# A change to a kernel

A Trainium2 kernel in Tile for eight cores. Each change is traced through the code before it is run; then its result is given, and at the end why.

## The inputs

From the reference program:

~~~python
D_MODEL = 1024
BATCH = 1
SEQ = 128
DEPTH = 2
DEC_BATCH = 1
DEC_SEQ = 1024
PAST_LEN = 128
GRID_W = 64
EPS = 1e-6
D_A = 512
SHORT_K = 3
EMB_DIM = 33
FILT_ORDER = 64
DECAY_TARGET = 1e-2
FAST_DECAY_PCT = 0.3
SLOW_DECAY_PCT = 1.5
MIN_DECAY = math.log(DECAY_TARGET) / SLOW_DECAY_PCT
MAX_DECAY = math.log(DECAY_TARGET) / FAST_DECAY_PCT
N_HEADS_B = 8
Q_RANK = 256
KV_RANK = 256
NOPE_DIM = 64
ROPE_DIM = 32
V_DIM = 64
ROPE_BASE = 10000.0
D_B = N_HEADS_B * V_DIM
QK_DIM = NOPE_DIM + ROPE_DIM
ATTN_SCALE = 1.0 / math.sqrt(QK_DIM)
Q_BLOCK = 128
D_C = 1024
N_GROUPS_C = 8
G_C = D_C // N_GROUPS_C
N_EVEN = (DEPTH + 1) // 2
N_ODD = DEPTH // 2
IN_E = 4 * D_A + Q_RANK + KV_RANK + ROPE_DIM + D_B
SPLIT_E = [3 * D_A, 4 * D_A, 4 * D_A + Q_RANK, 4 * D_A + Q_RANK + KV_RANK, 4 * D_A + Q_RANK + KV_RANK + ROPE_DIM]
kernel_name = 'hybrid_hyena_mla_fnet_prefix_step'
~~~

The reference program's inputs, by name, type and shape, before any split over the cores:

~~~text
x_prompt: bfloat16 [1, 128, 1024]
x_sample: bfloat16 [1, 1024, 1024]
c: bfloat16 [1, 1024]
cache_ckv: bfloat16 [1, 1, 128, 256]
cache_krope: bfloat16 [1, 1, 128, 32]
c_ctx: bfloat16 [1024]
norm_g: bfloat16 [2, 1024]
w_mod: bfloat16 [2, 1024, 3072]
b_mod: bfloat16 [2, 3072]
w_in_e: bfloat16 [1, 1024, 3104]
conv_w: bfloat16 [1, 3, 1536]
conv_b: bfloat16 [1, 1536]
filt_w1: bfloat16 [1, 33, 64]
filt_b1: bfloat16 [1, 64]
filt_w2: bfloat16 [1, 64, 64]
filt_b2: bfloat16 [1, 64]
filt_w3: bfloat16 [1, 64, 1024]
hyena_skip: bfloat16 [1, 512]
q_norm_g: bfloat16 [1, 256]
kv_norm_g: bfloat16 [1, 256]
w_uq: bfloat16 [1, 256, 768]
w_ukv: bfloat16 [1, 256, 1024]
w_out_e: bfloat16 [1, 1024, 1024]
w_in_o: bfloat16 [1, 1024, 2048]
fnet_w: bfloat16 [1, 8, 128, 128]
w_out_o: bfloat16 [1, 1024, 1024]
final_g: bfloat16 [1024]
~~~

## The kernel

This version passes the check below. Parts that the changes do not touch are left out, as marked.

~~~python
import math
import numpy as np
from concourse import mybir
import concourse.bass as bass
BF = mybir.dt.bfloat16
FH = mybir.dt.float16
F32 = mybir.dt.float32
ALU = mybir.AluOpType
ACT = mybir.ActivationFunctionType
AX = mybir.AxisListType
GROUPS = [list(range(8))]
EPS = 1e-6
SCALE = 1.0 / math.sqrt(96.0)
TWO_PI = 2.0 * math.pi
MESH = ("core_a", "core_b", "hbm")
def input_shard_spec():
    return {
        "x_sample": (None, MESH, None),
        "x_prompt": (None, MESH, None),
        "w_mod": (None, None, MESH),
        "b_mod": (None, MESH),
        "w_uq": (None, None, MESH),
        "w_ukv": (None, None, MESH),
        "fnet_w": (None, MESH, None, None),
    }
def perm128():
    p = np.arange(128)
    return 2 * (p % 64) + p // 64
def perm1024():
    return (128 * np.arange(8)[:, None] + perm128()[None, :]).reshape(-1)
# ... lines 31 to 48 left out
    def put(name, arr):
        arr = np.asarray(arr, dtype=np.float64)
        full = np.zeros((128, arr.shape[1]))
        full[: arr.shape[0]] = arr
        off[name] = (sum(a.shape[1] for a in cols), arr.shape[1])
        cols.append(full)
# ... lines 55 to 76 left out
    sg = np.array([-1.0, 1.0])[None, None, :, None]
# ... lines 78 to 111 left out
def kernel(tc, ins, outs):
    nc = tc.nc
    ins = {k: v[tuple(slice(None) for _ in v.shape)] for k, v in ins.items()}
    T = const_tables()
    off = T["off"]
    d_dct = nc.inline_tensor(T["dct"], name="k_dct")
    d_fseq = nc.inline_tensor(T["fseq"], name="k_fseq")
    d_blob = nc.inline_tensor(T["blob"], name="k_blob")
    d_ident = nc.inline_tensor(T["ident"], name="k_ident")
    d_rope = nc.inline_tensor(T["rope"], name="k_rope")
    d_z = nc.inline_tensor(T["z"], name="k_z")
    d_core = nc.inline_tensor(T["core"], name="k_core")
    pid_s = nc.sync.partition_id()
    with tc.tile_pool(name="sb", bufs=1) as sb, tc.tile_pool(
        name="ps", bufs=2, space=bass.MemoryType.PSUM
    ) as pp:
        def psB(shape, dt=F32, name="pB"):
            return pp.tile(shape, dt, name=name, tag="B", bufs=4)
        def psM(shape, dt=F32, name="pM"):
            return pp.tile(shape, dt, name=name, tag="M", bufs=4)
        CHAINS = (
            "woe oall", "dct opall", "xall0 woo0", "xall1 woo1", "wlat fseq0", "lall fseq1",
            "wmod0 mall1", "mall0 x_e", "wmod1 x_o", "farg0 farg1 on", "turn0 turn1 dft_k fo_p", "latTp onesf",
            "xT vx xa", "xh_s0 qT payu", "xh_p0 va payg", "hown sg gotu", "junk xg gotg", "z uA yT",
            "h1f uB wr yT1", "hd x1c sv xf", "habs thg ya thg1", "core x0c yRo", "vxT fo_s",
            "eo sq_e sq_o", "xs vxr t1_ks t1_s", "xp t2_ks t2_s", "hp0 ue", "cm_ks yRe", "cm_s sg1",
            "h2 dft_v PQ", "wz od", "lats latp dg1", "t1_kp t1_p", "t2_kp t2_p",
        )
        TAGS = {n: f"c{i}" for i, c in enumerate(CHAINS) for n in c.split()}
        def st(shape, dt, name, bufs=None):
            kw = {}
            if name in TAGS:
                kw["tag"] = TAGS[name]
            if bufs:
                kw["bufs"] = bufs
            return sb.tile(shape, dt, name=name, **kw)
        mm = nc.tensor.matmul
        V = nc.vector
        S = nc.scalar
        P = nc.gpsimd
        def after(one, anchor, sync=True):
            tc.add_manual_dep(
                one.ins, anchor.ins.name,
                mybir.DependencyInfo(
                    mybir.DependencyClass.Sync if sync else mybir.DependencyClass.NoSync,
                    mybir.DependencyReason.DATA,
                ),
                reason="order",
            )
            return one
        with tc.manual_schedule():
            wz = st([128, 512], FH, "wz")
            V.memset(wz[:], 0.0)
            dmy = st([128, 1], F32, "dmy")
            V.memset(dmy[:], 0.0)
            vecs = st([16, 128], BF, "vecs")
            vecn = st([24, 128], BF, "vecn")
            ident_t = st([128, 128], FH, "ident")
            xs = st([128, 1024], BF, "xs")
            xp = st([16, 1024], BF, "xp")
            wmod0 = st([128, 8, 384], BF, "wmod0")
            wmod1 = st([128, 8, 384], BF, "wmod1")
            bmod = st([2, 2, 384], BF, "bmod")
            z = st([33, 1152], FH, "z")
            fw1 = st([33, 64], BF, "fw1")
            fw2 = st([64, 64], BF, "fw2")
            fb = st([64, 2], BF, "fb")
            wm = st([128, 8, 320], BF, "wm")
            SY = nc.sync.dma_start
            wmv = ins["w_mod"].rearrange("l (k p) n -> l p k n", p=128)
            win = ins["w_in_e"][0].rearrange("(k p) n -> p k n", p=128)
            def load_wm(i):
                c0 = (512, 0, 1024, 1536, 2592)[i]
                SY(out=wm[:, :, 64 * i : 64 * i + 64], in_=win[:, :, bass.ds(pid_s * 64 + c0, 64)])
            P.dma_start(out=ident_t[:], in_=d_ident[:, :])
            P.dma_start(out=vecs[8:16, :], in_=ins["c_ctx"].rearrange("(k p) -> k p", p=128))
            P.dma_start(out=z[:], in_=d_z[:, :])
            P.dma_start(out=fw1[:], in_=ins["filt_w1"][0])
            P.dma_start(out=fb[:, 0:1], in_=ins["filt_b1"][0].unsqueeze(1))
            P.dma_start(out=fb[:, 1:2], in_=ins["filt_b2"][0].unsqueeze(1))
            P.dma_start(out=fw2[:], in_=ins["filt_w2"][0])
            ident = ident_t[:]
            for par in range(2):
                SY(
                    out=xs[64 * par : 64 * par + 64, :],
                    in_=ins["x_sample"][0].rearrange("(j t) d -> t j d", t=2)[par],
                )
            S.activation(dmy[:], dmy[:], ACT.Tanh)
            nc.scalar.dma_start(out=vecs[0:8, :], in_=ins["c"][0].rearrange("(k p) -> k p", p=128))
            nc.scalar.dma_start(out=xp[:], in_=ins["x_prompt"][0])
            for h in range(2):
                SY(out=wmod0[:, 4 * h : 4 * h + 4], in_=wmv[0][:, 4 * h : 4 * h + 4])
            SY(out=bmod[:], in_=ins["b_mod"].partition_broadcast(2))
            for i in range(3):
                load_wm(i)
            SY(out=vecn[0:16, :], in_=ins["norm_g"].rearrange("l (k p) -> (l k) p", p=128))
            SY(out=vecn[16:24, :], in_=ins["final_g"].rearrange("(k p) -> k p", p=128))
# ... lines 209 to 220 left out
            SIN_S = TWO_PI * (1.0 - 1e-6)
            junk = st([128, 1024], BF, "junk")
            def rstd_from(ss, parts, n, tag):
                r = st([128, n], F32, f"rs_{tag}")
                e = st([128, n], F32, f"re_{tag}")
                P.tensor_tensor(out=e[0:parts], in0=ss, in1=epst[0:parts, 0:1].broadcast_to((parts, n)), op=ALU.add)
                P.tensor_tensor(out=r[0:parts], in0=e[0:parts], in1=mhalf[0:parts, 0:n], op=ALU.pow)
                return r
            def mean_sq(dst, parts, src, n):
                S.activation(junk[0:parts, 0:n], src, ACT.Square, scale=1.0 / math.sqrt(n), accum_out=dst)
            def exchange(pairs, stream):
                with tc.collective(
                    replica_groups=GROUPS, shared_outs=[d for d, *_ in pairs], sems=len(pairs), stream=stream
                ) as cc:
                    incs = [
                        cc.remote_dma_broadcast_einops(d, s_, remote_sem=cc.sems[i], **{how: pat})
                        for i, (d, s_, how, pat) in enumerate(pairs)
                    ]
                    for i, (d, *_) in enumerate(pairs):
                        cc.wait_inc(cc.sems[i], incs[i], acquire=[d])
            def warm(n, cols=512, src=None):
                pw = psM([128, 512])
                for i in range(n):
                    mm(pw[:, 0:cols], lhsT=wz[:, 0:128], rhs=wz[:, 0:cols] if src is None else src, start=True, stop=True)
            ALLG = "R p f -> S p R f"
# ... lines 246 to 294 left out
            def filt_turn(layer, arg):
                turn = st([64, 1152], F32, f"turn{layer}")
                V.tensor_scalar(
                    out=turn[:], in0=arg[:, 0:1152], scalar1=12582912.0, scalar2=12582912.0, op0=ALU.add, op1=ALU.subtract
                )
                V.tensor_tensor(out=arg[:, 0:1152], in0=arg[:, 0:1152], in1=turn[:], op=ALU.subtract)
# ... lines 301 to 304 left out
            def mod_row(l, wmod):
                pm_ = psB([2, 384])
                for k in range(8):
                    mm(pm_[:], lhsT=silc[:, k], rhs=wmod[:, k], start=(k == 0), stop=(k == 7))
                mrow = st([2, 384], FH, f"mrow{l}")
                V.tensor_tensor(out=mrow[:], in0=pm_[:], in1=bmod[:, l], op=ALU.add)
                return mrow
# ... lines 312 to 341 left out
            def mcols(l, mall):
                pc = psB([128, 24, 2])
                for j in range(24):
                    mm(
                        pc[:, j], lhsT=mall[:, j // 3, (j % 3) * 128 : (j % 3) * 128 + 128], rhs=ident[0:2, 0:2],
                        start=True, stop=True,
                    )
                return pc
            def mcols2(l, pc):
                a = st([128, 2, 8], F32, f"ada_a{l}")
                sg_ = st([128, 2, 2, 8], F32, f"ada_s{l}")
                for c in range(2):
                    V.scalar_tensor_tensor(
                        out=a[:, c], in0=pc[:, 8:16, c], scalar=1.0, in1=vT[:, 8 * l : 8 * l + 8],
                        op0=ALU.add, op1=ALU.mult,
                    )
                    a_m = V.tensor_copy(sg_[:, 0, c], pc[:, 0:8, c])
                for c in range(2):
                    V.tensor_copy(sg_[:, 1, c], pc[:, 16:24, c])
                return a, sg_[:, 0], sg_[:, 1], a_m
            pc0 = mcols(0, mall0)
            warm(6)
# ... lines 364 to 367 left out
            for k in range(8):
                if k % 2 == 0:
                    V.tensor_scalar(
                        out=hown[:, k], in0=xT[:, k, 0:128], scalar1=a0[:, 0, k : k + 1], scalar2=s0[:, 0, k : k + 1],
                        op0=ALU.mult, op1=ALU.add,
                    )
            V.tensor_copy(xTr[:, :, 0:128], ptr[:])
# ... lines 375 to 381 left out
            cb = ins["conv_b"][0].rearrange("(g c) -> g c", g=3)
            ch = bass.ds(pid_s * 64, 64)
            after(SY(out=wlat[:, 0:4], in_=win[:, 0:4, 2048:2592]), a_m)
            SY(out=wlat[:, 4:8], in_=win[:, 4:8, 2048:2592])
            SY(out=core[:], in_=d_core[bass.ds(pid_s, 1)].rearrange("o p f -> (o p) f"))
            SY(out=fw3[:], in_=ins["filt_w3"][0].rearrange("k (d c) -> k d c", d=2)[:, :, bass.ds(pid_s * 64, 64)])
            SY(out=qg[:], in_=ins["q_norm_g"][0].partition_broadcast(128))
            SY(out=vb[0:3, 0:64], in_=cw[:, 1, ch])
# ... lines 390 to 393 left out
            SY(out=vb[7:8, 0:64], in_=cb[2:3, ch])
            SY(out=vb[8:9, 0:64], in_=cb[0:1, ch])
            SY(out=vb[9:10, 0:64], in_=ins["hyena_skip"][0:1, ch])
            dct = st([128, 8, 1024], FH, "dct")
            def load_dct(q):
                SY(out=dct[:, 2 * q : 2 * q + 2].rearrange("p b c -> p (b c)"), in_=d_dct[:, 2048 * q : 2048 * q + 2048])
            load_dct(0)
            wuq0 = st([128, 2, 128], BF, "wuq0")
            SY(out=wuq0[:, :, 0:96], in_=ins["w_uq"][0].rearrange("(k p) n -> p k n", p=128))
            wukv = st([128, 2, 128], BF, "wukv")
            SY(out=wukv[:], in_=ins["w_ukv"][0].rearrange("(k p) n -> p k n", p=128))
            load_dct(1)
            cckv = st([128, 256], BF, "cckv")
            SY(out=cckv[:], in_=ins["cache_ckv"][0, 0])
            SY(out=ckr[:, 64:96], in_=ins["cache_krope"][0, 0])
            load_dct(2)
            rope = st([128, 1024], FH, "rope")
            SY(out=rope[:], in_=d_rope[:, :])
            blob = st([128, T["blob"].shape[1]], FH, "blob")
            load_dct(3)
            SY(out=blob[:], in_=d_blob[:, :])
            for i in (3, 4):
                load_wm(i)
            def cst(name):
                o, n = off[name]
                return blob[:, o : o + n]
            def filt_sin():
                for d in range(2):
                    S.activation(
                        h2[:, d, 0:1024].rearrange("p (b t j) -> p b t j", b=8, t=2),
                        arg[:, d : d + 1024].rearrange("p (b j t) -> p b t j", b=8, t=2),
                        ACT.Sin, scale=SIN_S,
                    )
                    S.activation(h2[:, d, 1024:1152], arg[:, 1024 + d : 1152 + d], ACT.Sin, scale=SIN_S)
            hp0 = st([128, 8, 128], FH, "hp0")
            def filt_turn1():
                V.tensor_scalar(
                    out=turn1[:], in0=arg[:, 0:1152], scalar1=12582912.0, scalar2=12582912.0, op0=ALU.add, op1=ALU.subtract
                )
            turn1 = st([64, 1152], F32, "turn1")
            for k in range(8):
                xk = xall[k // 4][:, :, k % 4]
                src_s = xk[:, :, 0:128]
                src_p = xk[:, :, 128:144]
# ... lines 438 to 442 left out
                else:
                    V.tensor_scalar(
                        out=src_s, in0=src_s, scalar1=a0[:, 0, k : k + 1], scalar2=s0[:, 0, k : k + 1],
                        op0=ALU.mult, op1=ALU.add,
                    )
                P.tensor_scalar(
                    out=dst_p, in0=src_p, scalar1=a0[:, 1, k : k + 1], scalar2=s0[:, 1, k : k + 1],
                    op0=ALU.mult, op1=ALU.add,
                )
            for k in range(1, 8, 2):
# ... lines 453 to 459 left out
            P.memset(kT[96:97, :], 1.0)
            def proj_mm(c0, m, h, ps=None):
                n = 512 if h < 2 else 128
                pS = (ps or psB)([128, 512])
                for k in range(8):
                    rhs = xall[k // 4][:, 4 * h : 4 * h + 4, k % 4, 0:128] if h < 2 else hp0[:, k]
                    mm(pS[0:m, 0:n], lhsT=wm[:, k, c0 : c0 + m], rhs=rhs, start=(k == 0), stop=(k == 7))
                    if k == 3 and h < 2:
                        yield pS
                yield pS
            def run(g):
                r = None
                for r in g:
                    pass
                return r
            uA = st([128, 1156], FH, "uA")
            uB = st([64, 1156], FH, "uB")
# ... lines 477 to 480 left out
            def evac_u(u, m, ps_, h):
                if h < 2:
                    return S.copy(
                        u[0:m, 1 + 512 * h : 513 + 512 * h].rearrange("p (s j t) -> p s t j", s=4, t=2),
                        ps_[0:m].rearrange("p (s t j) -> p s t j", s=4, t=2),
                    )
                return S.copy(u[0:m, 1027:1155], ps_[0:m, 0:128])
            def lat_mm(hsrc):
                pl = psB([128, 512])
                pr_ = psB([128, 32])
                for k in range(8):
                    mm(pl[:], lhsT=hsrc(k), rhs=wlat[:, k, 0:512], start=(k == 0), stop=(k == 7))
                    mm(pr_[:], lhsT=hsrc(k), rhs=wlat[:, k, 512:544], start=(k == 0), stop=(k == 7))
                return pl, pr_
            def lat_norm(pl, tag):
                ss = st([128, 2], F32, f"ss_{tag}")
                for i in range(2):
                    mean_sq(ss[:, i : i + 1], 128, pl[:, 256 * i : 256 * i + 256], 256)
                r = rstd_from(ss[:], 128, 2, f"l{tag}")
                lat = st([128, 640], FH, f"lat{tag}")
                V.memset(lat[:, 512:640], 0.0)
                return r, lat
            def lat_scale(pl, r, lat):
                for i, g in enumerate((qg, kvg)):
                    V.scalar_tensor_tensor(
                        out=lat[:, 256 * i : 256 * i + 256], in0=pl[:, 256 * i : 256 * i + 256], scalar=r[:, i : i + 1],
                        in1=g[:], op0=ALU.mult, op1=ALU.mult,
                    )
            def lat_T(lat):
                pt = psB([128, 5, 128], FH)
                for i in range(5):
                    nc.tensor.transpose(pt[:, i], lat[:, 128 * i : 128 * i + 128], ident)
                return pt
# ... lines 514 to 564 left out
            for h in (1, 2):
                ps_ = run(proj_mm(128, 64, h, psM))
                evac_u(uB, 64, ps_, h)
            pj = psB([128, 8, 64])
# ... lines 569 to 582 left out
            def conv(u, m, d0, h):
                pS = (psB if u is uA else psM)([128, 512])
                n = 512 if h < 2 else 128
                for t in range(3):
                    if h < 2:
                        rhs = u[0:m, 512 * h + t : 512 * h + t + 512].rearrange("p (s j t) -> p s t j", s=4, t=2)
                    else:
                        rhs = u[0:m, 1026 + t : 1154 + t]
                    mm(pS[0:m, 0:n], lhsT=diag[0:m, d0 + t, 0:m], rhs=rhs, start=(t == 0), stop=(t == 2))
                return pS
            x1c = st([64, 1152], FH, "x1c")
            x0c = st([64, 1152], FH, "x0c")
            vx = st([64, 1152], FH, "vx")
            for h in range(3):
                t0, n = 512 * h, 512 if h < 2 else 128
                ps_ = conv(uA, 128, 0, h)
                S.activation(x1c[:, t0 : t0 + n], ps_[0:64, 0:n], ACT.Identity, bias=vbT[0:64, 6:7])
                S.activation(x0c[:, t0 : t0 + n], ps_[64:128, 0:n], ACT.Identity, bias=vbT[0:64, 8:9])
                ps_ = conv(uB, 64, 3, h)
                V.scalar_tensor_tensor(
                    out=vx[:, t0 : t0 + n], in0=ps_[0:64, 0:n], scalar=vbT[0:64, 7:8], in1=x1c[:, t0 : t0 + n],
                    op0=ALU.add, op1=ALU.mult,
                )
            plp, krp = lat_mm(lambda k: hp0[:, k])
            r_p, lat_p = lat_norm(plp, "p")
            S.activation(dmy[:], dmy[:], ACT.Exp)
            sv = st([64, 1152], FH, "sv")
            P.tensor_scalar(out=sv[:], in0=vx[:], scalar1=vbT[0:64, 9:10], scalar2=None, op0=ALU.mult)
            vxr = st([64, 1024], FH, "vxr")
            V.tensor_copy(vxr[:], vx[:, 0:1024][:, ::-1])
            vxT = st([128, 9, 2, 64], FH, "vxT")
            def vx_T():
                pvt = psB([128, 8, 2, 64], FH)
                for b in range(8):
                    nc.tensor.transpose(pvt[:, b, 0], vx[:, 128 * b : 128 * b + 128], ident[0:64, 0:64])
                for b in range(8):
                    nc.tensor.transpose(pvt[:, b, 1], vxr[:, 128 * b : 128 * b + 128], ident[0:64, 0:64])
                pvtp = psB([128, 64], FH)
                nc.tensor.transpose(pvtp[:], vx[:, 1024:1152], ident[0:64, 0:64])
                S.copy(vxT[:, 0:8], pvt[:])
                for d in range(2):
                    S.copy(vxT[:, 8, d], pvtp[:])
            latTp = st([128, 5, 128], FH, "latTp")
            stk = st([128, 32], BF, "stk")
            stc = st([128, 256], BF, "stc")
            def lat_p_scale():
                V.tensor_copy(lat_p[:, 512 + 64 : 512 + 96], krp[:])
                V.tensor_copy(stk[:], krp[:])
                lat_scale(plp, r_p, lat_p)
                V.scalar_tensor_tensor(
                    out=stc[:], in0=plp[:, 256:512], scalar=r_p[:, 1:2], in1=kvg[:], op0=ALU.mult, op1=ALU.mult
                )
            h0 = st([64, 4], F32, "h0")
            def norms():
                for i, (b0, b1, c0) in enumerate(((0, 8, 0), (8, 9, 1024))):
                    pn = psB([64, 2])
                    nb = (b1 - b0) * 2
                    q = 0
                    for b in range(b0, b1):
                        for d in range(2):
                            mm(pn[:, 0:1], lhsT=habs[:, b, d], rhs=ones[:], start=(q == 0), stop=(q == nb - 1))
                            q += 1
                            if q == 8:
                                yield
                    mm(pn[:, 1:2], lhsT=fw3[:, 1], rhs=h2c[:, i : i + 1], start=True, stop=True)
                    S.activation(h0[:, 2 * i : 2 * i + 1], pn[:, 1:2], ACT.Abs)
                    V.tensor_tensor(out=h0[:, 2 * i + 1 : 2 * i + 2], in0=pn[:, 0:1], in1=h0[:, 2 * i : 2 * i + 1], op=ALU.add)
                    yield
                V.reciprocal(rn[:], h0[:].rearrange("p (i c) -> p i c", c=2)[:, :, 1])
                V.tensor_scalar(out=rn[:, 0:1], in0=rn[:, 0:1], scalar1=1.0 / 32.0, scalar2=None, op0=ALU.mult)
                V.tensor_scalar(out=rn[:, 1:2], in0=rn[:, 1:2], scalar1=32.0 / 128.0, scalar2=None, op0=ALU.mult)
            def dft(src, o):
                for h in range(2):
                    po = psB([128, 4, 128])
                    for f in range(4 * h, 4 * h + 4):
                        for s_ in range(8):
                            mm(
                                po[:, f - 4 * h], lhsT=dct[:, s_, 128 * f : 128 * f + 128], rhs=src(s_),
                                start=(s_ == 0), stop=(s_ == 7),
                            )
                        if f % 4 < 3:
                            yield
                    S.copy(o[:, 4 * h : 4 * h + 4].rearrange("p f d c -> p f (d c)"), po[:])
                    yield
            def dft_p(src, o):
                po = psB([128, 2, 64])
                mm(po[:, 0], lhsT=cst("c128"), rhs=src[:, 0], start=True, stop=True)
                mm(po[:, 1], lhsT=cst("s128"), rhs=src[:, 1], start=True, stop=True)
                S.copy(o[:, 0], po[:])
            def cmul(eng, o, k0, k1, nb, tag, sign):
                t1 = st([128, nb, 2, 64], FH, f"t1_{tag}")
                t2 = st([128, nb, 2, 64], FH, f"t2_{tag}")
                r = st([128, nb, 2, 64], FH, f"cm_{tag}")
                for d in range(2):
                    eng.tensor_tensor(out=t1[:, :, d], in0=o[:, :, d], in1=k0, op=ALU.mult)
                    eng.tensor_tensor(out=t2[:, :, d], in0=o[:, :, 1 - d], in1=k1, op=ALU.mult)
                    eng.tensor_tensor(
                        out=r[:, :, d], in0=t1[:, :, d], in1=t2[:, :, d],
                        op=ALU.add if (sign > 0) == (d == 0) else ALU.subtract,
                    )
                return r
            bc = lambda nm, nb: cst(nm).unsqueeze(2).broadcast_to((128, nb, 64))
            dk = st([128, 8, 2, 64], FH, "dft_k")
            dkp = st([128, 1, 2, 64], FH, "dftp_k")
            dv = st([128, 8, 2, 64], FH, "dft_v")
            dvp = st([128, 1, 2, 64], FH, "dftp_v")
            g_dk = dft(lambda s_: eo[:, s_].rearrange("p d c -> p (d c)"), dk)
            g_dv = dft(lambda s_: vxT[:, s_].rearrange("p d c -> p (d c)"), dv)
            V.tensor_copy(kT[64:96, 0:128], ccT[64:96, 2])
            qT = st([128, 1152], FH, "qT")
            for h in range(2):
                c = slice(512 * h, 512 * h + 512)
                pq = psB([128, 512])
                for i in range(2):
                    mm(pq[:], lhsT=wuq0[:, i], rhs=lall[:, 4 * h : 4 * h + 4, i], start=(i == 0), stop=(i == 1))
                V.tensor_tensor(out=qT[:, c], in0=pq[:], in1=rope[:, c], op=ALU.mult)
                V.tensor_tensor(out=qT[64:96, c], in0=qT[64:96, c], in1=qT[96:128, c], op=ALU.add)
                pk = psB([128, 512])
                for i in range(2):
                    mm(pk[0:64], lhsT=wukv[:, i, 0:64], rhs=lall[:, 4 * h : 4 * h + 4, 2 + i], start=(i == 0), stop=(i == 1))
                S.copy(kT[0:64, 128 + 512 * h : 640 + 512 * h], pk[0:64])
                V.tensor_copy(
                    kT[64:96, 128 + 512 * h : 640 + 512 * h].rearrange("p (r t) -> p r t", r=4), lall[64:96, 4 * h : 4 * h + 4, 4]
                )
            pk2 = psB([128, 128])
            for i in range(2):
                mm(pk2[0:64], lhsT=wukv[:, i, 0:64], rhs=ccT[:, i], start=(i == 0), stop=(i == 1))
            S.copy(kT[0:64, 0:128], pk2[0:64])
            def prompt_qk():
                lat_p_scale()
                plt = lat_T(lat_p)
                V.tensor_copy(latTp[:], plt[:])
                V.tensor_copy(kT[64:96, 1152:1280], latTp[64:96, 4])
                pk2 = psB([128, 2, 128])
                for i in range(2):
                    mm(pk2[0:64, 0], lhsT=wukv[:, i, 0:64], rhs=latTp[:, 2 + i], start=(i == 0), stop=(i == 1))
                for i in range(2):
                    mm(pk2[0:96, 1], lhsT=wuq0[:, i, 0:96], rhs=latTp[:, i], start=(i == 0), stop=(i == 1))
                S.copy(kT[0:64, 1152:1280], pk2[0:64, 0])
                S.mul(qT[0:96, 1024:1152], pk2[0:96, 1], SCALE)
                SY(out=outs[2][0, 0], in_=stc[:])
                SY(out=outs[3][0, 0], in_=stk[:])
            va = st([128, 10, 65], FH, "va")
            P.memset(va[:, :, 64:65], 2.0)
            def values():
                for t0 in (0, 5):
                    pvv = psB([128, 5, 64])
                    for t in range(t0, t0 + 5):
                        for i in range(2):
                            lhs = ccT[:, i] if t == 0 else (lall[:, t - 1, 2 + i] if t < 9 else latTp[:, 2 + i])
                            mm(pvv[:, t - t0], lhsT=lhs, rhs=wukv[:, i, 64:128], start=(i == 0), stop=(i == 1))
                    S.copy(va[:, t0 : t0 + 5, 0:64], pvv[:])
                    yield
            mx = st([128, 9, 3], F32, "mx")
            V.memset(mx[:], -3.0e38)
            nm = st([128, 9], FH, "nm")
            def neg_max(g0, g1):
                m1 = st([128, 4], F32, f"m1_{g0}")
                n = g1 - g0
                V.reduce_max(m1[:, 0:n], mx[:, g0:g1], axis=AX.X)
                V.tensor_scalar(out=nm[:, g0:g1], in0=m1[:, 0:n], scalar1=-1.0, scalar2=None, op0=ALU.mult)
            def max_row(g0, g1):
                n = g1 - g0
                pmr = psB([128, 4, 128])
                for i in range(n):
                    mm(pmr[96:97, i], lhsT=nm[:, g0 + i : g0 + i + 1], rhs=ident, start=True, stop=True, tile_position=(0, 96))
                S.copy(qT[96:97, 128 * g0 : 128 * g1].rearrange("p (a b) -> p a b", b=128), pmr[96:97, 0:n])
            def maxima(g0, g1):
                if g0 == 8:
                    pS = psM([128, 512])
                    mm(pS[:, 0:128], lhsT=qT[0:96, 1024:1152], rhs=kT[0:96, 1152:1280], start=True, stop=True)
                    V.reduce_max(mx[:, 8, 0:1], pS[:, 0:128], axis=AX.X)
                    neg_max(8, 9)
                    yield
                    return
                pS2 = psM([128, 4, 128])
                for q in range(g0, g1):
                    mm(pS2[:, q - g0], lhsT=qT[0:96, 128 * q : 128 * q + 128], rhs=kT[0:96, 0:128], start=True, stop=True)
                V.reduce_max(mx[:, g0:g1, 2], pS2[:], axis=AX.X)
                yield
                for q in range(g0, g1):
                    for h in range(2):
                        pS = psM([128, 512])
                        mm(pS[:], lhsT=qT[0:96, 128 * q : 128 * q + 128], rhs=kT[0:96, 128 + 512 * h : 640 + 512 * h], start=True, stop=True)
                        V.reduce_max(mx[:, q, h : h + 1], pS[:], axis=AX.X)
                        yield
                neg_max(g0, g1)
                yield
            sg = st([128, 1152], FH, "sg")
            def gates():
                thg = st([128, 1152], FH, "thg")
                for h in range(3):
                    t0, n = 512 * h, 512 if h < 2 else 128
                    for ps_ in proj_mm(192, 128, h):
                        yield
                    c = slice(t0, t0 + n)
                    S.activation(thg[:, c], ps_[:, 0:n], ACT.Tanh, scale=0.5)
                    V.scalar_tensor_tensor(out=sg[:, c], in0=thg[:, c], scalar=1.0, in1=ps_[:, 0:n], op0=ALU.add, op1=ALU.mult)
                    yield
            yT = st([128, 8, 144], FH, "yT")
            on = st([128, 9, 128], FH, "on")
            P.memset(on[:, :, 0:64], 0.0)
            def attend(h):
                q0, qn = (512 * h, 512) if h < 2 else (1024, 128)
                kts = list(range(9)) if h < 2 else [9]
                nq = qn // 128
                po = psB([128, 4, 65], name="po")
                pend = []
                def pv_(j, kt, pe):
                    for q in range(nq):
                        mm(
                            po[:, q], lhsT=pe[:, 128 * q : 128 * q + 128], rhs=va[:, kt],
                            start=(j == 0 and q == 0), stop=(j == len(kts) - 1 and q == nq - 1),
                        )
                for j, kt in enumerate(kts):
                    pst = psM([128, 512])
                    mm(pst[:, 0:qn], lhsT=kT[:, 128 * kt : 128 * kt + 128], rhs=qT[0:97, q0 : q0 + qn], start=True, stop=True)
                    pe = st([128, 512], FH, "pexp", bufs=3)
                    S.activation(pe[:, 0:qn], pst[:, 0:qn], ACT.Exp)
                    pend.append((j, kt, pe))
                    if len(pend) > 2:
                        pv_(*pend.pop(0))
                    yield
                while pend:
                    pv_(*pend.pop(0))
                    yield
                rr_ = st([128, 4], F32, f"rr{h}")
                V.reciprocal(rr_[:, 0:nq], po[:, 0:nq, 64])
                V.tensor_tensor(
                    out=on[:, 4 * h : 4 * h + nq, 64:128], in0=po[:, 0:nq, 0:64],
                    in1=rr_[:, 0:nq].unsqueeze(2).broadcast_to((128, nq, 64)), op=ALU.mult,
                )
                yield
            def attend2(h):
                q0, qn = (512 * h, 512) if h < 2 else (1024, 128)
                nq = qn // 128
                pot = psB([128, 4, 128], FH)
                for q in range(nq):
                    nc.tensor.transpose(pot[:, q], on[:, 4 * h + q], ident)
                if h < 2:
                    V.tensor_tensor(
                        out=yT[64:128, 4 * h : 4 * h + 4, 0:128], in0=pot[64:128],
                        in1=sg[64:128, q0 : q0 + qn].rearrange("p (r t) -> p r t", r=4), op=ALU.mult,
                    )
                else:
                    V.tensor_tensor(
                        out=yT[64:128, :, 128:144], in0=pot[64:128, 0].rearrange("p (r t) -> p r t", r=8),
                        in1=sg[64:128, q0 : q0 + qn].rearrange("p (r t) -> p r t", r=8), op=ALU.mult,
                    )
            def weave(a, b, na=1, nb=1):
                done = object()
                while True:
                    for _ in range(na):
                        if next(a, done) is done:
                            return
                    for _ in range(nb):
                        next(b, None)
            def chain(*gs):
                for g in gs:
                    yield from g
            def chain_pairs(*gs):
                while True:
                    for g in gs:
                        next(g, None)
                    yield
            def step(f, *a):
                f(*a)
                yield
            def inverse(yv):
                py = []
                for h in range(2):
                    py.append(psB([128, 512]))
                    for f in range(8):
                        mm(
                            py[h][:], lhsT=yv[:, f].rearrange("p d c -> p (d c)"), rhs=dct[:, f, 512 * h : 512 * h + 512],
                            start=(f == 0), stop=(f == 7),
                        )
                        if f % 2 and f < 7:
                            yield
                    S.mul(wr[:, 512 * (1 - h) : 512 * (1 - h) + 512], py[h][64:128][:, ::-1], rn[:, 0:1])
                    yield
                for h in range(2):
                    c = slice(512 * h, 512 * h + 512)
                    V.tensor_tensor(out=wr[:, c], in0=wr[:, c], in1=sv[:, c], op=ALU.add)
                    V.scalar_tensor_tensor(
                        out=ya[:, c], in0=py[h][0:64], scalar=rn[:, 0:1], in1=wr[:, c], op0=ALU.mult, op1=ALU.add
                    )
                    V.tensor_tensor(
                        out=yT[0:64, 4 * h : 4 * h + 4, 0:128], in0=ya[:, c].rearrange("p (r t) -> p r t", r=4),
                        in1=xg[:, c].rearrange("p (r t) -> p r t", r=4), op=ALU.mult,
                    )
                    yield
            def hyena_prompt():
                yvp = cmul(V, dvp, kfp[:, :, 0], kfp[:, :, 1], 1, "p", -1)
                pyp = psB([128, 128])
                mm(pyp[0:64], lhsT=yvp[:, 0, 0], rhs=cst("c128"), start=True, stop=False)
                mm(pyp[0:64], lhsT=yvp[:, 0, 1], rhs=cst("s128"), start=False, stop=True)
                V.scalar_tensor_tensor(
                    out=ya[:, 1024:1152], in0=pyp[0:64], scalar=rn[:, 1:2], in1=sv[:, 1024:1152], op0=ALU.mult, op1=ALU.add
                )
                V.tensor_tensor(
                    out=yT[0:64, :, 128:144], in0=ya[:, 1024:1152].rearrange("p (r t) -> p r t", r=8),
                    in1=xg[:, 1024:1152].rearrange("p (r t) -> p r t", r=8), op=ALU.mult,
                )
            fill0 = chain(step(vx_T), g_dk)
            weave(maxima(0, 4), fill0)
            run(fill0)
            dft_p(eo[:, 8], dkp)
            kf = cmul(P, dk, bc("rc", 8), bc("rs", 8), 8, "ks", 1)
            kfp = cmul(P, dkp, bc("rcp", 1), bc("rsp", 1), 1, "kp", 1)
            woe = st([128, 8, 1024], BF, "woe")
            for h in range(2):
                SY(
                    out=woe[64 * h : 64 * h + 64],
                    in_=ins["w_out_e"][0, 512 * h : 512 * h + 512].rearrange("(s p) n -> p s n", p=64),
                )
            SY(out=wmod1[:], in_=wmv[1])
            wino = ins["w_in_o"][0].rearrange("(k p) n -> p k n", p=128)
            wio = []
            for i, wname in enumerate(("wu", "wg")):
                w_ = st([128, 8, 1024], BF, wname)
                for h in range(2):
                    SY(out=w_[:, 4 * h : 4 * h + 4], in_=wino[:, 4 * h : 4 * h + 4, 1024 * i : 1024 * i + 1024])
                wio.append(w_)
            fnw = st([128, 128], BF, "fnw")
            SY(out=fnw[:], in_=ins["fnet_w"][0, 0])
            fseq = [st([128, 4, 1024], FH, "fseq0")]
            SY(out=fseq[0][:].rearrange("p b c -> p (b c)"), in_=d_fseq[:, 0:4096])
            prompt_qk()
            fill = chain(g_dv, step(dft_p, vxT[:, 8], dvp), norms(), gates())
            vals = values()
            next(vals, None)
            max_row(0, 4)
            next(fill, None)
            next(vals, None)
            weave(maxima(8, 9), fill)
            next(fill, None)
            att0 = chain(attend(0), attend(2))
            weave(maxima(4, 8), chain_pairs(att0, fill))
            max_row(8, 9)
            max_row(4, 8)
            xg = st([64, 1152], FH, "xg")
            wr = st([64, 1024], FH, "wr")
            ya = st([64, 1152], FH, "ya")
            weave(fill, att0)
            run(att0)
            yv = cmul(V, dv, kf[:, :, 0], kf[:, :, 1], 8, "s", -1)
            V.tensor_tensor(out=xg[:], in0=x0c[:], in1=sg[0:64, :], op=ALU.mult)
            att1 = chain(attend(1))
            for _ in range(3):
                next(att1, None)
            mrow1 = mod_row(1, wmod1)
            attend2(0)
            attend2(2)
            weave(chain(step(hyena_prompt), inverse(yv)), att1)
            run(att1)
            attend2(1)
            mall1 = st([2, 8, 384], FH, "mall1")
            exchange([(mall1[:], mrow1[:], "repeat", ALLG)], "m")
            fseq.append(st([128, 4, 1024], FH, "fseq1"))
            SY(out=fseq[1][:].rearrange("p b c -> p (b c)"), in_=d_fseq[:, 4096:8192])
            woo = [st([128, 4, 1024], BF, f"woo{h}") for h in range(2)]
            woov = ins["w_out_o"][0].rearrange("(k p) n -> p k n", p=128)
            for h in range(2):
                SY(out=woo[h][:], in_=woov[:, 4 * h : 4 * h + 4])
            def late_small():
                pc1 = mcols(1, mall1)
                pab = psB([128, 2, 128])
                mm(pab[:, 0], lhsT=cst("gc"), rhs=fnw[:], start=True, stop=True)
                mm(pab[:, 1], lhsT=cst("gs"), rhs=fnw[:], start=True, stop=True)
                AB = st([128, 2, 128], FH, "AB")
                r = mcols2(1, pc1)
                V.tensor_copy(AB[:], pab[:])
                return r, AB
            def out_proj(y_t, w_t, gates_, res, tag, scaled, meantime):
                yR = st([128, 8, 144], FH, f"yR{tag}")
# ... lines 959 to 962 left out
                for f0 in (0, 3, 6):
# ... lines 964 to 969 left out
                    for i in range(n):
                        f = f0 + i
                        for c, sl in ((0, slice(0, 128)), (1, slice(128, 144))):
                            V.scalar_tensor_tensor(
                                out=x_[:, f, sl], in0=po[:, i, sl], scalar=gates_[:, c, f : f + 1], in1=res[:, f, sl],
                                op0=ALU.mult, op1=ALU.add,
                            )
                        scaled(x_, f)
                    S.activation(sq[:, f0 : f0 + n], x_[:, f0 : f0 + n], ACT.Square, scale=1.0 / 32.0)
                return x_, sq
            xa = st([128, 8, 146], FH, "xa")
            L1 = {}
            def between():
                (L1["a"], L1["s"], L1["g"], _), L1["AB"] = late_small()
                V.tensor_copy(xa[:, :, 144:146], L1["s"].rearrange("p c k -> p k c"))
            def scaled1(x_, f):
                for c, sl in ((0, slice(0, 128)), (1, slice(128, 144))):
                    if f % 2:
                        S.mul(xa[:, f, sl], x_[:, f, sl], L1["a"][:, c, f : f + 1])
                    else:
                        P.tensor_scalar(out=xa[:, f, sl], in0=x_[:, f, sl], scalar1=L1["a"][:, c, f : f + 1], scalar2=None, op0=ALU.mult)
# ... lines 991 to 1041 left out
            PQ = st([128, 2, 1152], FH, "PQ")
# ... lines 1043 to 1078 left out
            def scaled2(x_, f):
                if f % 2:
                    S.mul(xf[:, f], x_[:, f], vT[:, 16 + f : 17 + f])
                else:
                    P.tensor_scalar(out=xf[:, f], in0=x_[:, f], scalar1=vT[:, 16 + f : 17 + f], scalar2=None, op0=ALU.mult)
# ... lines 1084 to 1112 left out
~~~

## The check

Each version is built for the chip and then run in the instruction-level simulator with its race detector on. The run must end, and the outputs must be finite and agree with the reference within bounds. A version can fail by a data race, a semaphore race, a deadlock, NaN or inf, wrong values, a read of memory that it has not written, or a refusal by the build. The simulator fills memory that was never written with NaN and refuses most reads of bytes that still belong to an earlier tile. Tile gives a tile its slot at its first write; tiles of one tag take their slots in the order in which the code first writes them, while other ready work may be reordered; a deadlock over slots is found when the kernel is built.

## Change 1, to the kernel above

~~~diff
--- before.py
+++ after.py
@@ -182,7 +182,7 @@
             win = ins["w_in_e"][0].rearrange("(k p) n -> p k n", p=128)
             def load_wm(i):
                 c0 = (512, 0, 1024, 1536, 2592)[i]
-                SY(out=wm[:, :, 64 * i : 64 * i + 64], in_=win[:, :, bass.ds(pid_s * 64 + c0, 64)])
+                return SY(out=wm[:, :, 64 * i : 64 * i + 64], in_=win[:, :, bass.ds(pid_s * 64 + c0, 64)])
             P.dma_start(out=ident_t[:], in_=d_ident[:, :])
             P.dma_start(out=vecs[8:16, :], in_=ins["c_ctx"].rearrange("(k p) -> k p", p=128))
             P.dma_start(out=z[:], in_=d_z[:, :])
@@ -412,8 +412,6 @@
             blob = st([128, T["blob"].shape[1]], FH, "blob")
             load_dct(3)
             SY(out=blob[:], in_=d_blob[:, :])
-            for i in (3, 4):
-                load_wm(i)
             def cst(name):
                 o, n = off[name]
                 return blob[:, o : o + n]
@@ -627,8 +625,8 @@
             stc = st([128, 256], BF, "stc")
             def lat_p_scale():
                 V.tensor_copy(lat_p[:, 512 + 64 : 512 + 96], krp[:])
+                lat_scale(plp, r_p, lat_p)
                 V.tensor_copy(stk[:], krp[:])
-                lat_scale(plp, r_p, lat_p)
                 V.scalar_tensor_tensor(
                     out=stc[:], in0=plp[:, 256:512], scalar=r_p[:, 1:2], in1=kvg[:], op0=ALU.mult, op1=ALU.mult
                 )
@@ -695,7 +693,9 @@
                 pq = psB([128, 512])
                 for i in range(2):
                     mm(pq[:], lhsT=wuq0[:, i], rhs=lall[:, 4 * h : 4 * h + 4, i], start=(i == 0), stop=(i == 1))
-                V.tensor_tensor(out=qT[:, c], in0=pq[:], in1=rope[:, c], op=ALU.mult)
+                a_q = V.tensor_tensor(out=qT[:, c], in0=pq[:], in1=rope[:, c], op=ALU.mult)
+                if h == 0:
+                    a_q0 = a_q
                 V.tensor_tensor(out=qT[64:96, c], in0=qT[64:96, c], in1=qT[96:128, c], op=ALU.add)
                 pk = psB([128, 512])
                 for i in range(2):
@@ -709,10 +709,11 @@
                 mm(pk2[0:64], lhsT=wukv[:, i, 0:64], rhs=ccT[:, i], start=(i == 0), stop=(i == 1))
             S.copy(kT[0:64, 0:128], pk2[0:64])
             def prompt_qk():
-                lat_p_scale()
                 plt = lat_T(lat_p)
                 V.tensor_copy(latTp[:], plt[:])
                 V.tensor_copy(kT[64:96, 1152:1280], latTp[64:96, 4])
+                yield
+                yield
                 pk2 = psB([128, 2, 128])
                 for i in range(2):
                     mm(pk2[0:64, 0], lhsT=wukv[:, i, 0:64], rhs=latTp[:, 2 + i], start=(i == 0), stop=(i == 1))
@@ -720,8 +721,7 @@
                     mm(pk2[0:96, 1], lhsT=wuq0[:, i, 0:96], rhs=latTp[:, i], start=(i == 0), stop=(i == 1))
                 S.copy(kT[0:64, 1152:1280], pk2[0:64, 0])
                 S.mul(qT[0:96, 1024:1152], pk2[0:96, 1], SCALE)
-                SY(out=outs[2][0, 0], in_=stc[:])
-                SY(out=outs[3][0, 0], in_=stk[:])
+                yield
             va = st([128, 10, 65], FH, "va")
             P.memset(va[:, :, 64:65], 2.0)
             def values():
@@ -849,31 +849,30 @@
                 f(*a)
                 yield
             def inverse(yv):
-                py = []
                 for h in range(2):
-                    py.append(psB([128, 512]))
+                    py = psB([128, 512])
                     for f in range(8):
                         mm(
-                            py[h][:], lhsT=yv[:, f].rearrange("p d c -> p (d c)"), rhs=dct[:, f, 512 * h : 512 * h + 512],
+                            py[:], lhsT=yv[:, f].rearrange("p d c -> p (d c)"), rhs=dct[:, f, 512 * h : 512 * h + 512],
                             start=(f == 0), stop=(f == 7),
                         )
                         if f % 2 and f < 7:
                             yield
-                    S.mul(wr[:, 512 * (1 - h) : 512 * (1 - h) + 512], py[h][64:128][:, ::-1], rn[:, 0:1])
+                    S.mul(wr[:, 512 * (1 - h) : 512 * (1 - h) + 512], py[64:128][:, ::-1], rn[:, 0:1])
+                    c = slice(512 * h, 512 * h + 512)
+                    V.scalar_tensor_tensor(
+                        out=ya[:, c], in0=py[0:64], scalar=rn[:, 0:1], in1=sv[:, c], op0=ALU.mult, op1=ALU.add
+                    )
                     yield
-                for h in range(2):
+                for h in (1, 0):
                     c = slice(512 * h, 512 * h + 512)
-                    V.tensor_tensor(out=wr[:, c], in0=wr[:, c], in1=sv[:, c], op=ALU.add)
-                    V.scalar_tensor_tensor(
-                        out=ya[:, c], in0=py[h][0:64], scalar=rn[:, 0:1], in1=wr[:, c], op0=ALU.mult, op1=ALU.add
-                    )
+                    V.tensor_tensor(out=ya[:, c], in0=ya[:, c], in1=wr[:, c], op=ALU.add)
                     V.tensor_tensor(
                         out=yT[0:64, 4 * h : 4 * h + 4, 0:128], in0=ya[:, c].rearrange("p (r t) -> p r t", r=4),
                         in1=xg[:, c].rearrange("p (r t) -> p r t", r=4), op=ALU.mult,
                     )
                     yield
             def hyena_prompt():
-                yvp = cmul(V, dvp, kfp[:, :, 0], kfp[:, :, 1], 1, "p", -1)
                 pyp = psB([128, 128])
                 mm(pyp[0:64], lhsT=yvp[:, 0, 0], rhs=cst("c128"), start=True, stop=False)
                 mm(pyp[0:64], lhsT=yvp[:, 0, 1], rhs=cst("s128"), start=False, stop=True)
@@ -884,12 +883,21 @@
                     out=yT[0:64, :, 128:144], in0=ya[:, 1024:1152].rearrange("p (r t) -> p r t", r=8),
                     in1=xg[:, 1024:1152].rearrange("p (r t) -> p r t", r=8), op=ALU.mult,
                 )
-            fill0 = chain(step(vx_T), g_dk)
+            lat_p_scale()
+            pqk = prompt_qk()
+            def dk_and_prompt():
+                for i, _ in enumerate(g_dk):
+                    yield
+                    if i in (0, 2, 4):
+                        next(pqk, None)
+            fill0 = chain(step(vx_T), dk_and_prompt())
             weave(maxima(0, 4), fill0)
             run(fill0)
             dft_p(eo[:, 8], dkp)
             kf = cmul(P, dk, bc("rc", 8), bc("rs", 8), 8, "ks", 1)
             kfp = cmul(P, dkp, bc("rcp", 1), bc("rsp", 1), 1, "kp", 1)
+            after(load_wm(3), a_q0)
+            load_wm(4)
             woe = st([128, 8, 1024], BF, "woe")
             for h in range(2):
                 SY(
@@ -908,7 +916,9 @@
             SY(out=fnw[:], in_=ins["fnet_w"][0, 0])
             fseq = [st([128, 4, 1024], FH, "fseq0")]
             SY(out=fseq[0][:].rearrange("p b c -> p (b c)"), in_=d_fseq[:, 0:4096])
-            prompt_qk()
+            run(pqk)
+            SY(out=outs[2][0, 0], in_=stc[:])
+            SY(out=outs[3][0, 0], in_=stk[:])
             fill = chain(g_dv, step(dft_p, vxT[:, 8], dvp), norms(), gates())
             vals = values()
             next(vals, None)
@@ -924,17 +934,19 @@
             xg = st([64, 1152], FH, "xg")
             wr = st([64, 1024], FH, "wr")
             ya = st([64, 1152], FH, "ya")
+            yv = cmul(V, dv, kf[:, :, 0], kf[:, :, 1], 8, "s", -1)
+            yvp = cmul(V, dvp, kfp[:, :, 0], kfp[:, :, 1], 1, "p", -1)
             weave(fill, att0)
             run(att0)
-            yv = cmul(V, dv, kf[:, :, 0], kf[:, :, 1], 8, "s", -1)
-            V.tensor_tensor(out=xg[:], in0=x0c[:], in1=sg[0:64, :], op=ALU.mult)
-            att1 = chain(attend(1))
-            for _ in range(3):
+            att1 = attend(1)
+            for _ in range(2):
                 next(att1, None)
             mrow1 = mod_row(1, wmod1)
+            V.tensor_tensor(out=xg[:], in0=x0c[:], in1=sg[0:64, :], op=ALU.mult)
             attend2(0)
             attend2(2)
-            weave(chain(step(hyena_prompt), inverse(yv)), att1)
+            hyena_prompt()
+            weave(inverse(yv), att1)
             run(att1)
             attend2(1)
             mall1 = st([2, 8, 384], FH, "mall1")
~~~

### Trace

1. Hunks in order.
   - `load_wm` returns its `SY` call.
   - The early loop over parts 3 and 4, which fills `wm[:, :, 192:320]`, is removed.
   - In `lat_p_scale`, `lat_scale` now precedes the `stk` copy.
   - `a_q0` names the first `qT` multiply.
   - `prompt_qk` becomes a generator with three yields. Its call to `lat_p_scale` and its two output DMAs move out.
   - `inverse` keeps one `py` (PSUM tag B) per half, and the sum is regrouped through `ya`.
   - `yvp` leaves `hyena_prompt`.
   - `lat_p_scale()` comes before `fill0`, which now weaves `pqk` into `g_dk`.
   - `load_wm(3)` and `load_wm(4)` come after `kfp`, the first tied to `a_q0`.
   - The output DMAs follow `run(pqk)`.
   - `yv` and `yvp` (tags of `t1_s`, `t2_s`, `cm_s`, `t1_p`, `t2_p`) come before `weave(fill, att0)`.
   - `att1` advances twice instead of three times, `xg` follows `mod_row`, and `hyena_prompt()` is called outright.

2. Does anything read `wm[:, :, 192:320]` before its new load? The printed readers go through `lhsT=wm[:, k, c0 : c0 + m]`. The call `proj_mm(128, 64, h, psM)` covers 128 to 191, and `gates` with `proj_mm(192, 128, h)` covers 192 to 319. `gates` is the last member of `fill`, created after both loads. Part 3 writes 192:256 and part 4 writes 256:320, so all 128 columns are filled. Lines 514 to 564 are left out and nothing is assumed about them. The printed readers come after the writers and Tile adds their DMA wait.

3. Can `after(load_wm(3), a_q0)` close a cycle on the sync queue? `after` needs `.ins` of both, and the passing line `after(SY(...), a_m)` has the same kinds of operands, a DMA and a VectorE result. `a_q0` is bound in the trip `h == 0`. It needs `pq`, hence `wuq0` and `lall`, and also `rope`. The printed loads of `wuq0` and `rope` stand earlier on SY, and `lall` is consumed before this line. None of them is issued behind the waiting DMA, so the wait is met. Offsets still come from `pid_s`, which is bound once at the top.

4. Does the new generator do all its work, before its consumers? `g_dk` yields three times plus once per half, eight in all, i = 0 to 7. Resuming after i = 0 runs the first piece: transposes, `latTp`, `kT[64:96, 1152:1280]`. Resuming after i = 2 reaches the second bare `yield`. Resuming after i = 4 emits the `pk2` matmuls, `S.copy` into `kT[0:64, 1152:1280]` and `S.mul` into `qT[0:96, 1024:1152]`.

   `maxima(0, 4)` yields 1 + 8 + 1 = 10 times, so `fill0` gets ten calls: `vx_T`, eight dk yields, then the end. `run(fill0)` and `run(pqk)` cover any remainder. The readers, `maxima(8, 9)`, `values` at t = 9 and `attend(2)`, come later. `maxima(0, 4)` reads only `kT` 0:1152.

5. Are `lat_p`, `stc` and `stk` written before they are read? `lat_p_scale()` is emitted directly before `pqk` is made. `lat_norm` zeroes 512:640, the copy fills 576:608 and `lat_scale` fills 0:512, so all 640 columns read by `lat_T` exist. The swapped `stk` copy touches neither `lat_p` nor `plp`. The DMAs of `stc` and `stk` follow their VectorE writers, and Tile makes the wait.

6. Can PSUM tag B, with four slots, jam in the woven region? Formerly `plp` and `krp` stayed live through `fill0`; they now end before it. During `vx_T` the live tiles are `pvt` and `pvtp`. Afterwards there is one dft `po` plus `plt` or `pk2`, each drained within its own piece. At most two persist by code order, plus tiles awaiting an already emitted reader. `plt` is [128, 5, 128] FH, 1280 bytes, one bank. No slot waits on an instruction later in its own engine's order.

7. Is `dv` complete when `yv` is traced early? `fill` is advanced once after `max_row(0, 4)`, once by `weave(maxima(8, 9), fill)` (one yield) and once more: 3. `maxima(4, 8)` yields ten times, and each `chain_pairs` trip advances `fill` once: 13. `g_dv` needs 8, `dft_p` makes 9 and `norms` yields 10 to 12. The 13th call finishes `rn` and enters `gates`. Both `dv` and `dvp` are therefore wholly written, with four calls to spare.

8. Do the earlier `cmul` tiles upset a slot chain? In `xs vxr t1_ks t1_s`, `vxr` is last read in `vx_T`, and `t1_ks` is used by the GpSimd `cmul` already emitted, so `t1_s` is fourth in order. The chain with `t2_s` and the chains with `t1_p` and `t2_p` behave alike. `cm_s` precedes `sg1`. VectorE waits for `kf` and `kfp` on GpSimd; those need `dk`, `dkp` and `blob`, all emitted or loaded earlier. There is no ring. `hyena_prompt` reads `yvp` through its closure only when called, after the assignment.

9. Does `ya` take its slot too soon? Its chain is `habs thg ya thg1`. `weave(fill, att0)` returns only when `fill` is exhausted, so the `thg` accesses are emitted first. `hyena_prompt()` then makes the first `ya` write. `xg` is now written after `mod_row` but before `hyena_prompt`, and its inputs `sg` and `x0c` are complete. `attend2` reads `sg` and `on`, not `xg`.

10. Is the regrouped `inverse` the same sum? Trip h = 0 writes `wr[512:1024]` and `ya[0:512] = py*rn + sv`. Trip h = 1 writes `wr[0:512]` and `ya[512:1024]`. The second loop adds `wr` for h = 1, then for h = 0, each half after its producer. The old result was `py*rn + (wr + sv)`, so only fp16 rounding order differs.

    The new operands are one PSUM input with SBUF `sv`, then two SBUF inputs both starting at partition 0, which VectorE may take. ScalarE and VectorE both read one `py` bank. The Trainium skill's PSUM page says even two reads of one bank and quadrant collide; here partitions 64:128 and 0:64 are different quadrants, and both are accesses to one tile that Tile orders.

11. Do two starts of `att1` disturb `attend(1)`? `po` is first written when `len(pend) > 2`, so on the third call, now inside `weave(inverse(yv), att1)`. Two `pexp` tiles are pending out of three slots. The third call fills the last, then `pv_` reads the first, so the fourth can proceed. `attend` yields 9 + 2 + 1 = 12; ten remain for ten `inverse` yields, and `run(att1)` ends the tail before `attend2(1)`. Tag B holds at most `po` and the `py` tiles there.

12. Nothing followed through leads to a failure, and no new SBUF tile name appears. The riskiest new access is the early read of `dv` by `yv`; the ten yields of `maxima(4, 8)` driving `chain_pairs(att0, fill)` close it. The late `wm` columns come next, closed by `gates` being traced after `load_wm(4)`. The forecast is that this version passes.

Verdict before the run: it passes the check (chance of passing: 92 in 100).

### Result

The version passed the check.

## Why change 1 passed

A near version read memory that it had not written, or went out of bounds:

~~~text
concourse.bass_interp.WorkerFailure: Worker process crashed during simulation: 1 (exit code 1), 2 (exit code 1), 3 (exit code 1), 4 (exit code 1), 5 (exit code 1), 6 (exit code 1), 7 (exit code 1), 8 (exit code 1)
Worker 1 raised RuntimeError: Attempt to read data for sbuf tensor yT_704 (id: 114) accessed memory that's potentially conflicting with
- uA_418 (line 147, id: 73)
(The other workers' errors are in this exception's `raised`, and on stderr.)
~~~

From that version to this one:

~~~diff
--- before.py
+++ after.py
@@ -946,5 +946,6 @@
             attend2(0)
             attend2(2)
-            weave(chain(inverse(yv)), chain(att1, step(hyena_prompt)))
+            hyena_prompt()
+            weave(inverse(yv), att1)
             run(att1)
             attend2(1)
~~~

The easiest place to break is the prompt part of the Hyena output. `hyena_prompt` is the only printed writer of `yT[0:64, :, 128:144]`. The passing version emits it outright with `hyena_prompt()` before `weave(inverse(yv), att1)`.

The near version put it at the end of the second argument: `chain(att1, step(hyena_prompt))`. `weave` returns as soon as its first generator ends and does not drain the second. `inverse` yields 4 per half plus 2, so 10. `attend(1)` yields 9 + 2 + 1 = 12, and two were taken earlier, so 10 remain. The ten calls on the second argument all go to `att1`. Reaching `step(hyena_prompt)` takes an eleventh, which never comes. `run(att1)` finishes only `att1`, and the outer `chain` object is dropped, so those columns are never written.

The message fits: a read of `yT` met bytes still belonging to `uA`, and "z uA yT" gives both one slot. The reader is likely in `out_proj`, partly left out. The rule comes from the code of `weave`; the refusal is the simulator's. The older `weave(chain(step(hyena_prompt), inverse(yv)), att1)` was safe because the first argument is always exhausted.

On a chip. No chip run of this version is shown, and a pass in the simulator leaves that open.

The trace in hindsight. The forecast was right. Step 11 came nearest: "ten remain for ten `inverse` yields" is exactly the count that starves anything queued behind `att1`, and step 9 places the outright `hyena_prompt()`. Neither step asks whether every part of `yT` gets a writer, and step 12 ranks the early read of `dv` as riskiest instead. Recounted: 13 calls on `fill` against the 9 that `dv` and `dvp` need, 8 yields of `g_dk`, ten calls on `fill0`. The pass settles the doubts about slots in steps 6, 8 and 9, which belong to the build, and in the simulator the rounding order in step 10. Step 2 left lines 514 to 564 open, and no printed reader depended on them.

To carry over. When work moves between the arguments of an interleaver that stops with its first generator, count both sides' yields and check that a step queued last in the second is reached or drained. Then check that every slice of the output tile still has an emitted writer.
